# Projection phase: splitting the next tile's activations in the last unit of a trip, moving the RMS statistic ahead, and issuing weight loads before stores

A Trainium2 kernel in raw Bass, reviewed for correctness before it was run.

## The reference

~~~python
import jax, jax.numpy as jnp
from jax import lax
import numpy as np
D_MODEL = 1024
BATCH = 1
SEQ = 2048
DEPTH = 1
DEC_BATCH = 1
DEC_SEQ = 32
PAST_LEN = 512
CHUNK = 64
PAST_CHUNKS = 8
ATT_WINDOW = PAST_CHUNKS * CHUNK
BAND = ATT_WINDOW + CHUNK
MIX_W = D_MODEL
ATT_W = MIX_W // 2
CONV_W = MIX_W - ATT_W
HEAD_DIM = 64
N_HEADS = ATT_W // HEAD_DIM
REL_CLIP = 128
N_REL = 2 * REL_CLIP + 1
CONV_WIDTH = 31
CONV_HIST = CONV_WIDTH - 1
D_FF = -(-8 * D_MODEL // (3 * 256)) * 256
PLE_DIM = 256
IN_COLS = 3 * ATT_W + 2 * CONV_W
EPS = 1e-6
NEG = -1e30
kernel_name = 'hybrid_chunk_attn_conformer_conv_step'
def rms_norm(x, g):
    xf = x.astype(jnp.float32)
    y = xf * lax.rsqrt(jnp.mean(xf * xf, axis=-1, keepdims=True) + EPS)
    return (y * g.astype(jnp.float32)).astype(x.dtype)
def layer_norm(x, g, b):
    xf = x.astype(jnp.float32)
    mu = jnp.mean(xf, axis=-1, keepdims=True)
    xc = xf - mu
    y = xc * lax.rsqrt(jnp.mean(xc * xc, axis=-1, keepdims=True) + EPS)
    return (y * g.astype(jnp.float32) + b.astype(jnp.float32)).astype(x.dtype)
def project_mix_inputs(h, g_mix, w_in, q_gain, k_gain):
    u = rms_norm(h, g_mix)
    z = u @ w_in
    q, k, v, a, b = jnp.split(z, [ATT_W, 2 * ATT_W, 3 * ATT_W, 3 * ATT_W + CONV_W], axis=-1)
    shp = h.shape[:-1] + (N_HEADS, HEAD_DIM)
    q = rms_norm(q.reshape(shp), q_gain)
    k = rms_norm(k.reshape(shp), k_gain)
    v = v.reshape(shp)
    glu = a * jax.nn.sigmoid(b)
    return q, k, v, glu
def band_attend(q, k, v, q_pos, k_pos, rel_bias):
    s = jnp.einsum('nqhd,nkhd->nhqk', q.astype(jnp.float32), k.astype(jnp.float32)) * (HEAD_DIM ** -0.5)
    dist = q_pos[:, None] - k_pos[None, :]
    bias = rel_bias.astype(jnp.float32)[:, jnp.clip(dist, -REL_CLIP, REL_CLIP) + REL_CLIP]
    qc = (q_pos // CHUNK)[:, None]
    kc = (k_pos // CHUNK)[None, :]
    mask = (k_pos[None, :] >= 0) & (kc <= qc) & (kc >= qc - PAST_CHUNKS)
    s = jnp.where(mask, s + bias, NEG)
    p = jax.nn.softmax(s, axis=-1).astype(v.dtype)
    return jnp.einsum('nhqk,nkhd->nqhd', p, v)
def prompt_attention(q, k, v, rel_bias):
    n, s = q.shape[0], q.shape[1]
    n_chunks = s // CHUNK
    pad = jnp.zeros((n, ATT_WINDOW, N_HEADS, HEAD_DIM), k.dtype)
    kp = jnp.concatenate([pad, k], axis=1)
    vp = jnp.concatenate([pad, v], axis=1)
    def one_chunk(c):
        start = c * CHUNK
        qc = lax.dynamic_slice_in_dim(q, start, CHUNK, axis=1)
        kc = lax.dynamic_slice_in_dim(kp, start, BAND, axis=1)
        vc = lax.dynamic_slice_in_dim(vp, start, BAND, axis=1)
        q_pos = start + jnp.arange(CHUNK)
        k_pos = start - ATT_WINDOW + jnp.arange(BAND)
        return band_attend(qc, kc, vc, q_pos, k_pos, rel_bias)
    out = lax.map(one_chunk, jnp.arange(n_chunks))
    return jnp.moveaxis(out, 0, 1).reshape(n, s, ATT_W)
def conv_module_tail(glu, hist, conv_w, conv_b, ln_g, ln_b):
    xp = jnp.concatenate([hist, glu], axis=1)
    y = lax.conv_general_dilated(xp, conv_w[:, None, :], (1,), 'VALID',
                                 dimension_numbers=('NWC', 'WIO', 'NWC'),
                                 feature_group_count=CONV_W)
    y = y + conv_b
    return jax.nn.silu(layer_norm(y, ln_g, ln_b))
def finish_layer(h, att, cv, p, w_out, g_ffn, w_gate_up, w_down, g_ple, w_ple_gate, w_ple_proj):
    h = h + jnp.concatenate([att, cv], axis=-1) @ w_out
    u = rms_norm(h, g_ffn)
    gate, up = jnp.split(u @ w_gate_up, 2, axis=-1)
    h = h + (jax.nn.silu(gate) * up) @ w_down
    g = jax.nn.sigmoid(rms_norm(h, g_ple) @ w_ple_gate)
    return h + g * (p @ w_ple_proj)
def setup_inputs(seed: int = 0) -> dict:
    key = jax.random.key(seed)
    ks = jax.random.split(key, 23)
    rows = min(ATT_WINDOW, PAST_LEN)
    def nrm(k, shape, scale):
        return jax.random.normal(k, shape, jnp.float32) * scale
    return {
        'x_prompt': nrm(ks[0], (BATCH, SEQ, D_MODEL), 1.0),
        'x_sample': nrm(ks[1], (DEC_BATCH, DEC_SEQ, D_MODEL), 1.0),
        'p_prompt': nrm(ks[2], (DEPTH, BATCH, SEQ, PLE_DIM), 1.0),
        'p_sample': nrm(ks[3], (DEPTH, DEC_BATCH, DEC_SEQ, PLE_DIM), 1.0),
        'cache_k': nrm(ks[4], (DEPTH, DEC_BATCH, rows, N_HEADS, HEAD_DIM), 1.0),
        'cache_v': nrm(ks[5], (DEPTH, DEC_BATCH, rows, N_HEADS, HEAD_DIM), 0.5),
        'state_conv': nrm(ks[6], (DEPTH, DEC_BATCH, CONV_HIST, CONV_W), 0.5),
        'g_mix': 1.0 + nrm(ks[7], (DEPTH, D_MODEL), 0.02),
        'w_in': nrm(ks[8], (DEPTH, D_MODEL, IN_COLS), D_MODEL ** -0.5),
        'q_gain': 1.0 + nrm(ks[9], (DEPTH, HEAD_DIM), 0.02),
        'k_gain': 1.0 + nrm(ks[10], (DEPTH, HEAD_DIM), 0.02),
        'rel_bias': nrm(ks[11], (DEPTH, N_HEADS, N_REL), 0.1),
        'conv_w': nrm(ks[12], (DEPTH, CONV_WIDTH, CONV_W), CONV_WIDTH ** -0.5),
        'conv_b': nrm(ks[13], (DEPTH, CONV_W), 0.01),
        'conv_ln_g': 1.0 + nrm(ks[14], (DEPTH, CONV_W), 0.02),
        'conv_ln_b': nrm(ks[15], (DEPTH, CONV_W), 0.01),
        'w_out': nrm(ks[16], (DEPTH, MIX_W, D_MODEL), MIX_W ** -0.5),
        'g_ffn': 1.0 + nrm(ks[17], (DEPTH, D_MODEL), 0.02),
        'w_gate_up': nrm(ks[18], (DEPTH, D_MODEL, 2 * D_FF), D_MODEL ** -0.5),
        'w_down': nrm(ks[19], (DEPTH, D_FF, D_MODEL), D_FF ** -0.5),
        'g_ple': 1.0 + nrm(ks[20], (DEPTH, D_MODEL), 0.02),
        'w_ple_gate': nrm(ks[21], (DEPTH, D_MODEL, D_MODEL), D_MODEL ** -0.5),
        'w_ple_proj': nrm(ks[22], (DEPTH, PLE_DIM, D_MODEL), PLE_DIM ** -0.5),
    }
def reference(x_prompt, x_sample, p_prompt, p_sample, cache_k, cache_v, state_conv,
              g_mix, w_in, q_gain, k_gain, rel_bias, conv_w, conv_b, conv_ln_g, conv_ln_b,
              w_out, g_ffn, w_gate_up, w_down, g_ple, w_ple_gate, w_ple_proj):
    hp, hs = x_prompt, x_sample
    n_p, s_p = x_prompt.shape[0], x_prompt.shape[1]
    n_s, l_s = x_sample.shape[0], x_sample.shape[1]
    keep_p = min(ATT_WINDOW, s_p)
    rows_s = cache_k.shape[2]
    kp_l, vp_l, cp_l, ks_l, vs_l, cs_l = [], [], [], [], [], []
    for i in range(DEPTH):
        q, k, v, glu = project_mix_inputs(hp, g_mix[i], w_in[i], q_gain[i], k_gain[i])
        att = prompt_attention(q, k, v, rel_bias[i])
        hist0 = jnp.zeros((n_p, CONV_HIST, CONV_W), glu.dtype)
        cv = conv_module_tail(glu, hist0, conv_w[i], conv_b[i], conv_ln_g[i], conv_ln_b[i])
        hp_next = finish_layer(hp, att, cv, p_prompt[i], w_out[i], g_ffn[i], w_gate_up[i],
                               w_down[i], g_ple[i], w_ple_gate[i], w_ple_proj[i])
        kp_l.append(k[:, s_p - keep_p:])
        vp_l.append(v[:, s_p - keep_p:])
        cp_l.append(glu[:, s_p - CONV_HIST:])
        hp = hp_next
        q, k, v, glu = project_mix_inputs(hs, g_mix[i], w_in[i], q_gain[i], k_gain[i])
        k_all = jnp.concatenate([cache_k[i], k], axis=1)
        v_all = jnp.concatenate([cache_v[i], v], axis=1)
        q_pos = PAST_LEN + jnp.arange(l_s)
        k_pos = PAST_LEN - rows_s + jnp.arange(rows_s + l_s)
        att = band_attend(q, k_all, v_all, q_pos, k_pos, rel_bias[i]).reshape(n_s, l_s, ATT_W)
        cv = conv_module_tail(glu, state_conv[i], conv_w[i], conv_b[i], conv_ln_g[i], conv_ln_b[i])
        hs_next = finish_layer(hs, att, cv, p_sample[i], w_out[i], g_ffn[i], w_gate_up[i],
                               w_down[i], g_ple[i], w_ple_gate[i], w_ple_proj[i])
        ks_l.append(k_all[:, l_s:])
        vs_l.append(v_all[:, l_s:])
        conv_all = jnp.concatenate([state_conv[i], glu], axis=1)
        cs_l.append(conv_all[:, l_s:])
        hs = hs_next
    new_k_prompt = jnp.stack(kp_l)
    new_v_prompt = jnp.stack(vp_l)
    new_conv_prompt = jnp.stack(cp_l)
    new_k_sample = jnp.stack(ks_l)
    new_v_sample = jnp.stack(vs_l)
    new_conv_sample = jnp.stack(cs_l)
    return (hp, hs, new_k_prompt, new_v_prompt, new_conv_prompt, new_k_sample, new_v_sample, new_conv_sample)
_drawn_inputs = setup_inputs
def setup_inputs(seed=0):
    import zlib
    import numpy as np
    out = dict(_drawn_inputs(seed))
    spreads = {}
    factors = {'q_gain': 31.469,
     'rel_bias': 8.0,
     'conv_b': 7.398,
     'conv_ln_g': 6.148,
     'conv_ln_b': 25.997,
     'g_ffn': 4.444,
     'g_ple': 64.0}
    for name, (base, spread) in spreads.items():
        noise = np.random.default_rng([zlib.crc32(name.encode()), seed]).standard_normal(out[name].shape)
        drawn = base * np.exp(spread * noise) if base else spread * noise
        out[name] = __import__('jax').numpy.asarray(drawn.astype(out[name].dtype))
    for name, factor in factors.items():
        out[name] = (out[name] * factor).astype(out[name].dtype)
    return out
~~~

## The kernel before

This version passed the check below.

Parts that the change does not touch are left out, as marked.

~~~python
from contextlib import ExitStack
import concourse.bass as bass
from concourse import mybir
F32 = mybir.dt.float32
F32R = mybir.dt.float32r
ACT = mybir.ActivationFunctionType
ALU = mybir.AluOpType
AX = mybir.AxisListType
P = 128
D = 1024
SEQ, DEC = 2048, 32
NT = SEQ + DEC
NB = 5
N = NT // NB
KD = D // P
AW = 512
CT = AW // P
HEADS, HD = 8, 64
CHUNK, PAST = 64, 512
TAPS, HIST = 31, 30
FF = 2816
KF = FF // P
PLE = 256
KP = PLE // P
EPS = 1e-6
NEG = -1e30
TG = 104
NG = N // TG
V_GMIX, V_GFFN, V_GPLE, V_GQ, V_GK, V_CB, V_LG, V_LB, V_CW = 0, 8, 16, 24, 25, 26, 30, 34, 38
NVEC = V_CW + CT * TAPS
GPAD = HIST + SEQ + HIST + DEC
CW = 32
NCH = N // CW
EXT = 767
def build(nc, t):
    with ExitStack() as ctx:
        def sb(name, shape, dt=F32, until=None):
            return (until or ctx).enter_context(nc.sbuf_tensor(name, shape, dt))
        def dram(name, shape, dt):
            return nc.dram_tensor(name, shape, dt, kind="Internal").ap()
# ... lines 41 to 64 left out
def constants(nc, t, c, s):
    with ExitStack() as ctx:
        vec_in, raw_in, passed, cleared, filled, shaped, zeroed, high, low = (
            ctx.enter_context(nc.semaphore(n)) for n in (
                "vec_in", "raw_in", "passed", "cleared", "filled", "shaped", "zeroed", "high", "low"))
        raw = ctx.enter_context(nc.sbuf_tensor("k_raw", [P, 2, CT * PAST], F32))
        hi, lo = (ctx.enter_context(nc.sbuf_tensor(n, [P, 2, CT * PAST], F32R)) for n in ("k_hi", "k_lo"))
        zero = ctx.enter_context(nc.sbuf_tensor("k_zero", [P, CT, HIST], F32))
# ... lines 73 to 75 left out
        def _(sp):
            sp.dma_start(raw[:, 0, :], t["ckT"]).then_inc(raw_in, 16)
            sp.dma_start(raw[:, 1, :], t["cvT"]).then_inc(raw_in, 16)
            sp.dma_start(c["vec"][:, :], t["vec"]).then_inc(vec_in, 16)
            sp.dma_start(t["o_ck"], t["ck_rows"]).then_inc(passed, 16)
            sp.dma_start(t["o_cv"], t["cv_rows"]).then_inc(passed, 16)
# ... lines 82 to 84 left out
            for q, name in enumerate("kv"):
                sp.wait_ge(high, q + 1)
                sp.dma_start(s["c" + name + "h"], hi[:, q, :].bitcast(F32)).then_inc(passed, 16)
                sp.wait_ge(low, q + 1)
# ... lines 89 to 91 left out
        def _(act):
            act.wait_ge(raw_in, 32)
            for q in range(2):
                nc.scalar.activation(hi[:, q, :], raw[:, q, :], ACT.Copy).then_inc(high, 1)
        @block.vector
        def _(dve):
# ... lines 98 to 107 left out
            for q in range(2):
                dve.wait_ge(high, q + 1)
                nc.vector.tensor_tensor(lo[:, q, :], raw[:, q, :], hi[:, q, :].bitcast(F32), ALU.subtract).then_inc(low, 1)
        @block.gpsimd
        def _(pool):
# ... lines 113 to 122 left out
            nc.gpsimd.affine_select(out=c["selT"][:, :, :], in_=c["selT"][:, :, :], compare_op=ALU.is_ge,
                                    fill=0.0, base=HD - 1, pattern=[[-P, 8], [-1, P]], channel_multiplier=HD)
def passes(nc, out, w, u, kts, first, last):
    mm = None
    for n, (kw, ku) in enumerate(kts):
# ... lines 128 to 131 left out
class WeightRing:
    def __init__(self, nc, ctx, tag, kmax):
        self.nc = nc
        self.raw = ctx.enter_context(nc.sbuf_tensor(f"{tag}w_raw", [P, 2, kmax, P], F32))
        self.hi = ctx.enter_context(nc.sbuf_tensor(f"{tag}w_hi", [P, 2, kmax, P], F32R))
        self.lo = ctx.enter_context(nc.sbuf_tensor(f"{tag}w_lo", [P, 2, kmax, P], F32R))
        self.loaded = [ctx.enter_context(nc.semaphore(f"{tag}w_loaded{i}")) for i in range(2)]
        self.hi_done = ctx.enter_context(nc.semaphore(f"{tag}w_hi_done"))
        self.lo_done = ctx.enter_context(nc.semaphore(f"{tag}w_lo_done"))
        self.used = ctx.enter_context(nc.semaphore(f"{tag}w_used"))
    def load(self, sp, src, slot, kts):
        sp.dma_start(self.raw[:, slot, 0:kts, :].rearrange("p k c -> p (k c)"), src).then_inc(self.loaded[slot], 16)
    def high(self, act, v, pair, slot, kts):
        act.wait_ge(self.loaded[slot], pair * 16 + 16)
        act.wait_ge(self.used, v + 1)
        self.nc.scalar.activation(self.hi[:, slot, 0:kts, :], self.raw[:, slot, 0:kts, :],
                                  ACT.Copy).then_inc(self.hi_done, 1)
    def low(self, pool, v, slot, kts):
        pool.wait_ge(self.hi_done, v + 1)
        self.nc.gpsimd.tensor_tensor(self.lo[:, slot, 0:kts, :], self.raw[:, slot, 0:kts, :],
                                     self.hi[:, slot, 0:kts, :].bitcast(F32), ALU.subtract).then_inc(self.lo_done, 1)
def wrapped(b):
    return (b + 1) % NB
def project(nc, t, c, s):
    NU = 20
    QK, VU, GU = 8, 8, 12
    FIN = 10
    with ExitStack() as ctx:
        def sb(name, shape, dt=F32):
            return ctx.enter_context(nc.sbuf_tensor("a_" + name, shape, dt))
        def ps(name, shape):
            return ctx.enter_context(nc.psum_tensor("a_" + name, shape, F32))
        def sem(name):
            return ctx.enter_context(nc.semaphore("a_" + name))
# ... lines 166 to 171 left out
        zqk = sb("zqk", [P, QK, N])
        zsq = sb("zsq", [P, 2, N])
        sd16, r16 = sb("sd16", [16, N]), sb("r16", [16, N])
        zn = sb("zn", [P, 2, N])
        znh, znl = sb("znh", [P, 2, N], F32R), sb("znl", [P, 2, N], F32R)
        z = sb("z", [P, 2, N])
        vt = sb("vt", [TG, NG, AW])
        vh, vl = sb("vh", [TG, NG, AW], F32R), sb("vl", [TG, NG, AW], F32R)
        sig = sb("sig", [P, N])
        glu = sb("glu", [P, 2, N])
        acc = ps("acc", [P, 2, 512])
        ps_rs = ps("ps_rs", [P, 512])
        ps_ss = ps("ps_ss", [P, 512])
        ps_bc = ps("ps_bc", [P, 2, 512])
        ps_vt = ps("ps_vt", [P, 2, 512])
        x_in, x_hi, x_lo, x_sq, x_sum = sem("x_in"), sem("x_hi"), sem("x_lo"), sem("x_sq"), sem("x_sum")
        rs_mm, rs_sd, rs = sem("rs_mm"), sem("rs_sd"), sem("rs")
        z_out, z_sq = sem("z_out"), sem("z_sq")
        ss_mm, ss_sd, ss_r = sem("ss_mm"), sem("ss_sd"), sem("ss_r")
        bc_mm, zn_out, znh_out, znl_out = sem("bc_mm"), sem("zn_out"), sem("znh_out"), sem("znl_out")
        v_tr, v_out, vh_out, vl_out = sem("v_tr"), sem("v_out"), sem("vh_out"), sem("vl_out")
        sig_out, glu_out = sem("sig_out"), sem("glu_out")
        st_qk = [sem("st_q"), sem("st_k")]
        st_v = sem("st_v")
        st_glu = [sem("st_g0"), sem("st_g1")]
        vec = c["vec"]
        def weights(sp, i):
            m = i % NU
            ring.load(sp, t["w_in"][m * P:(m + 1) * P, :], i % 2, KD)
        block = ctx.enter_context(nc.Block())
        @block.sync
        def _(sp):
            sp.dma_start(x[:, :, :].rearrange("p k n -> p (k n)"), t["x"][0:P, :]).then_inc(x_in, 16)
            weights(sp, 0)
            weights(sp, 1)
            for i in range(2, 4):
                sp.wait_ge(ring.lo_done, i - 1)
                weights(sp, i)
            sp.sem_inc(st_v, 48)
            for q in range(2):
                sp.sem_inc(st_qk[q], (32, 48)[q])
                sp.sem_inc(st_glu[q], 32)
            with sp.Fori(0, NB) as b:
                for i in range(NU):
                    if i == 2:
                        sp.wait_ge(x_hi, b * KD + KD)
                        sp.wait_ge(x_lo, b * KD + KD)
                        sp.dma_start(x[:, :, :].rearrange("p k n -> p (k n)"),
                                     t["x"][bass.ds(wrapped(b) * P, P), :]).then_inc(x_in, 16)
                    if FIN <= i < FIN + QK:
                        j = i - FIN
                        m, q = j // 2, j % 2
                        rows = slice(m * P, (m + 1) * P)
                        sp.wait_ge(znl_out, b * QK + (j + 1))
                        sp.dma_start(s["qk"[q] + "h"][rows, bass.ds(b * N, N)], znh[:, q, :].bitcast(F32)).then_inc(st_qk[q], 16)
                        sp.dma_start(s["qk"[q] + "l"][rows, bass.ds(b * N, N)], znl[:, q, :].bitcast(F32)).then_inc(st_qk[q], 16)
                        if q:
                            sp.dma_start(t["o_k"][rows, bass.ds(b * N, N)], zn[:, q, :]).then_inc(st_qk[q], 16)
                    if i == VU + CT:
                        sp.wait_ge(vl_out, b * CT + CT)
                        for dst, src in ((t["o_v"], vt[:, :, :]), (s["vh"], vh[:, :, :].bitcast(F32)),
                                         (s["vl"], vl[:, :, :].bitcast(F32))):
                            sp.dma_start(dst[bass.ds(b * N, N), :].rearrange("(g p) d -> p g d", p=TG),
                                         src).then_inc(st_v, 16)
                    if i > GU and i % 2:
                        m = (i - GU) // 2
                        sp.wait_ge(glu_out, b * CT + (m + 2))
                        rows, cut = slice(m * P, (m + 1) * P), N - DEC
                        sp.dma_start(t["o_g"][rows, bass.ds(b * N + HIST, cut)],
                                     glu[:, m % 2, 0:cut]).then_inc(st_glu[m % 2], 16)
                        sp.dma_start(t["o_g"][rows, bass.ds(b * N + (b >> 2) * HIST + (HIST + cut), DEC)],
                                     glu[:, m % 2, cut:N]).then_inc(st_glu[m % 2], 16)
                    sp.wait_ge(ring.lo_done, b * NU + (i + 3))
                    weights(sp, i + 4)
            for q in range(2):
                sp.wait_ge(ring.loaded[q], 16 * (NU * NB // 2 + 2))
                sp.wait_ge(st_qk[q], (32, 48)[q] * (1 + NB * CT))
                sp.wait_ge(st_glu[q], 32 * (1 + 2 * NB))
            sp.wait_ge(x_in, 16 * (NB + 1))
            sp.wait_ge(st_v, 48 * (NB + 1))
        @block.scalar
        def _(act):
            def square_x(n_in):
                act.wait_ge(x_in, n_in)
                nc.scalar.activation(xsq[:, :, :], x[:, :, :], ACT.Square).then_inc(x_sq, 1)
            square_x(16)
            ring.high(act, 0, 0, 0, KD)
            ring.high(act, 1, 0, 1, KD)
            with act.Fori(0, NB) as b:
                act.wait_ge(x_in, b * 16 + 16)
                act.wait_ge(ring.used, b * NU + 2)
                for k in range(KD):
                    nc.scalar.activation(uh[:, k, :], x[:, k, :], ACT.Identity,
                                         scale=vec[:, V_GMIX + k:V_GMIX + k + 1]).then_inc(x_hi, 1)
                for i in range(NU):
                    ring.high(act, b * NU + (i + 2), b * (NU // 2) + (i + 2) // 2, i % 2, KD)
                    if i == 0:
                        act.wait_ge(rs_mm, b + 1)
                        nc.scalar.activation(sd[:, :], ps_rs[:, 0:N], ACT.Sqrt, scale=1.0 / D,
                                             bias=c["eps"][:, :]).then_inc(rs_sd, 1)
                    if i == 4:
                        square_x(b * 16 + 32)
                    if i < QK:
                        act.wait_ge(z_out, b * NU + (i + 3))
                        if i >= 2:
                            act.wait_ge(ss_mm, b * QK + (i - 1))
                        nc.scalar.activation(zsq[:, i % 2, :], zqk[:, i, :], ACT.Square).then_inc(z_sq, 1)
                    if i == QK:
                        act.wait_ge(ss_mm, b * QK + QK)
                        nc.scalar.activation(sd16[:, :], ps_ss[0:16, 0:N], ACT.Sqrt, scale=1.0 / HD,
                                             bias=c["eps"][0:16, :]).then_inc(ss_sd, 1)
                    if VU < i <= VU + CT:
                        m = i - 1 - VU
                        act.wait_ge(v_tr, b * CT + (m + 1))
                        act.wait_ge(st_v, b * 48 + 48)
                        nc.scalar.activation(vh[:, :, m * P:(m + 1) * P],
                                             ps_vt[0:TG, m % 2, :].rearrange("p (g d) -> p g d", g=NG),
                                             ACT.Copy).then_inc(vh_out, 1)
                    if FIN <= i < FIN + QK:
                        j = i - FIN
                        q = j % 2
                        act.wait_ge(zn_out, b * QK + (j + 1))
                        nc.scalar.activation(znh[:, q, :], zn[:, q, :], ACT.Copy).then_inc(znh_out, 1)
                    if i > GU and i % 2:
                        m = (i - GU) // 2
                        act.wait_ge(z_out, b * NU + (i + 3))
                        nc.scalar.activation(sig[:, :], z[:, 1, :], ACT.Sigmoid).then_inc(sig_out, 1)
        @block.gpsimd
        def _(pool):
            ring.low(pool, 0, 0, KD)
            ring.low(pool, 1, 1, KD)
            with pool.Fori(0, NB) as b:
                for i in range(NU):
                    ring.low(pool, b * NU + (i + 2), i % 2, KD)
        @block.vector
        def _(dve):
            def sum_x(n):
                dve.wait_ge(x_sq, n)
                nc.vector.tensor_reduce(out=ssum[:, :], in_=xsq[:, :, :].rearrange("p k n -> p n k"),
                                        axis=AX.X, op=ALU.add).then_inc(x_sum, 1)
            sum_x(1)
            dve.sem_inc(z_out, 2)
            dve.sem_inc(glu_out, 1)
            with dve.Fori(0, NB) as b:
                for k in range(KD):
                    dve.wait_ge(x_hi, b * KD + (k + 1))
                    nc.vector.scalar_tensor_tensor(ul[:, k, :], x[:, k, :], vec[:, V_GMIX + k:V_GMIX + k + 1],
                                                   uh[:, k, :].bitcast(F32), ALU.mult, ALU.subtract).then_inc(x_lo, 1)
                for i in range(NU):
                    if i == 0:
                        dve.wait_ge(rs_sd, b + 1)
                        dve.wait_ge(z_out, b * NU + 2)
                        nc.vector.reciprocal(rstd[:, :], sd[:, :]).then_inc(rs, 1)
                        dve.wait_ge(rs, b + 1)
                    if i == 5:
                        sum_x(b + 2)
                    dve.wait_ge(ring.used, b * NU + (i + 3))
                    if i == VU or (i >= GU and i % 2 == 0):
                        dve.wait_ge(glu_out, b * CT + (max(i - GU, 0) // 2 + 1))
                    dst = zqk[:, i, :] if i < QK else z[:, i % 2, :]
                    nc.vector.tensor_tensor(dst, acc[:, i % 2, 0:N], rstd[:, :], ALU.mult).then_inc(z_out, 1)
                    if i == QK:
                        dve.wait_ge(ss_sd, b + 1)
                        nc.vector.reciprocal(r16[:, :], sd16[:, :]).then_inc(ss_r, 1)
                    if VU < i <= VU + CT:
# ... lines 337 to 341 left out
                        nc.vector.tensor_tensor(vl[:, :, cols], tr, vh[:, :, cols].bitcast(F32),
                                                ALU.subtract).then_inc(vl_out, 1)
                    if FIN <= i < FIN + QK:
                        j = i - FIN
                        q = j % 2
                        gain = vec[:, V_GK:V_GK + 1] if q else c["gq8"][:, :]
                        dve.wait_ge(bc_mm, b * QK + (j + 1))
                        dve.wait_ge(st_qk[q], (b * CT + (j // 2 + 1)) * (32, 48)[q])
                        nc.vector.scalar_tensor_tensor(zn[:, q, :], zqk[:, j, :], gain, ps_bc[:, q, 0:N],
                                                       ALU.mult, ALU.mult).then_inc(zn_out, 1)
                        dve.wait_ge(zn_out, b * QK + (j + 1))
                        dve.wait_ge(znh_out, b * QK + (j + 1))
                        nc.vector.tensor_tensor(znl[:, q, :], zn[:, q, :], znh[:, q, :].bitcast(F32),
                                                ALU.subtract).then_inc(znl_out, 1)
                    if i > GU and i % 2:
                        m = (i - GU) // 2
                        dve.wait_ge(sig_out, b * CT + (m + 1))
                        dve.wait_ge(z_out, b * NU + (i + 3))
                        dve.wait_ge(st_glu[m % 2], b * 64 + 32 * (m // 2 + 1))
                        nc.vector.tensor_tensor(glu[:, m % 2, :], z[:, 0, :], sig[:, :],
                                                ALU.mult).then_inc(glu_out, 1)
        @block.tensor
        def _(pe):
            pe.sem_inc(ring.used, 2)
            with pe.Fori(0, NB) as b:
                for i in range(NU):
                    pe.wait_ge(ring.lo_done, b * NU + (i + 1))
                    pe.wait_ge(z_out, b * NU + (i + 1))
                    w = [lambda k: ring.hi[:, i % 2, k, :], lambda k: ring.lo[:, i % 2, k, :]]
                    u = [lambda k: uh[:, k, :], lambda k: ul[:, k, :]]
                    if i == 0:
                        for k in range(KD):
                            pe.wait_ge(x_lo, b * KD + (k + 1))
                            mm = passes(nc, acc[:, 0, 0:N], w, u, [(k, k)], k == 0, k == KD - 1)
                    else:
                        mm = passes(nc, acc[:, i % 2, 0:N], w, u, [(k, k) for k in range(KD)], True, True)
                    mm.then_inc(ring.used, 1)
                    if i == 0:
                        pe.wait_ge(x_sum, b + 1)
                        nc.tensor.matmul(ps_rs[:, 0:N], c["ones"][:, :], ssum[:, :], start=True,
                                         stop=True).then_inc(rs_mm, 1)
                    if 1 <= i <= QK:
                        j = i - 1
                        pe.wait_ge(z_sq, b * QK + (j + 1))
                        nc.tensor.matmul(ps_ss[0:16, 0:N], c["sel"][:, j, :], zsq[:, j % 2, :], start=j == 0,
                                         stop=j == QK - 1).then_inc(ss_mm, 1)
                    if VU < i <= VU + CT:
                        m = i - 1 - VU
                        pe.wait_ge(z_out, b * NU + (i + 2))
                        if m >= 2:
                            pe.wait_ge(vl_out, b * CT + (m - 1))
                        for g in range(NG):
                            tr = nc.tensor.transpose(ps_vt[0:TG, m % 2, g * P:(g + 1) * P],
                                                     z[:, (i - 1) % 2, g * TG:(g + 1) * TG], c["ident"][:, :])
                        tr.then_inc(v_tr, 1)
                    if FIN <= i < FIN + QK:
                        j = i - FIN
                        pe.wait_ge(ss_r, b + 1)
                        if j >= 2:
                            pe.wait_ge(zn_out, b * QK + (j - 1))
                        nc.tensor.matmul(ps_bc[:, j % 2, 0:N], c["selT"][:, j, :], r16[:, :], start=True,
                                         stop=True).then_inc(bc_mm, 1)
def attend(nc, t, c, s):
    PQ, GT, WIN, PW = P, 6, 6 * P, 5 * P
    UG = 2 * HEADS
    HP = HEADS // 2
    with ExitStack() as ctx:
        def sb(name, shape, dt=F32):
            return ctx.enter_context(nc.sbuf_tensor("b_" + name, shape, dt))
        def ps(name, shape):
            return ctx.enter_context(nc.psum_tensor("b_" + name, shape, F32))
        def sem(name):
            return ctx.enter_context(nc.semaphore("b_" + name))
# ... lines 415 to 439 left out
        FIRST = [{"g": g, "slot": g % 2, "pairs": [pair(j, 4 - 2 * g) for j in range(2)]} for g in range(2)]
        SAMPLE = {"g": 8, "slot": 0,
# ... lines 442 to 473 left out
        def _(sp):
# ... lines 475 to 496 left out
            G = 2 * PQ
            load_q(0, 0, G)
            load_window(FIRST[0])
            ext = t["ext"]
            sp.dma_start(bias[:, :, :], bass.AP(ext.tensor, P - 1, [[EXT - 1, P], [P * EXT, HEADS], [1, PW]])).then_inc(bias_in, 16)
            for ch in range(NCH):
                gw_load(sp, t, c["gw"], 0, ch, gw_in)
# ... lines 504 to 530 left out
        def _(pool):
# ... lines 532 to 534 left out
            for ct in range(CT):
                yc = y[:, ct, :].rearrange("p (a b) -> p a b", b=CW)
                w0 = V_CW + ct * TAPS
                nc.gpsimd.tensor_scalar(yc, gw[:, ct, :, 0:CW], vec[:, w0:w0 + 1],
                                        vec[:, V_CB + ct:V_CB + ct + 1], ALU.mult, ALU.add).then_inc(cv_step, 1)
            for k in range(1, TAPS):
                for ct in range(CT):
# ... lines 542 to 545 left out
                    nc.gpsimd.tensor_scalar(tc, gw[:, ct, :, k:k + CW], vec[:, wk:wk + 1], 0.0,
                                            ALU.mult, ALU.add).then_inc(cv_step, 1)
                    pool.wait_ge(cv_step, CT + 2 * n + 1)
                    nc.gpsimd.tensor_tensor(yc, yc, tc, ALU.add).then_inc(cv_step, 1)
                    n += 1
        @block.vector
        def _(dve):
            dve.wait_ge(bias_in, 16)
            nc.vector.memset(bias[0:CHUNK, :, PW - CHUNK:PW], NEG).then_inc(masked, 1)
            nc.vector.memset(bias[CHUNK:P, :, 0:CHUNK], NEG).then_inc(masked, 1)
            def run(groups, n0, k0, g0):
                us = units(groups)
# ... lines 558 to 573 left out
                def normalise(i):
# ... lines 575 to 581 left out
                    nc.vector.tensor_scalar(pr[0:mq, q, 0:w], pr[0:mq, q, 0:w], rinv[0:mq, q:q + 1], None,
                                            ALU.mult).then_inc(pn_done, 1)
                def low(i):
                    u = us[i]
# ... lines 586 to 614 left out
        def _(act):
            def run(groups, n0, k0, g0):
# ... lines 617 to 619 left out
                def exp(i):
# ... lines 621 to 623 left out
                    nc.scalar.activation(pr[0:mq, q, 0:w], pr[0:mq, q, 0:w], ACT.Exp, scale=-1.0,
                                         bias=nmx[0:mq, q:q + 1], accum_out=rsum[0:mq, q:q + 1]).then_inc(ex_done, 1)
                def high(i):
                    u = us[i]
                    act.wait_ge(tr_done, n0 + (i + 1))
# ... lines 629 to 656 left out
        def _(pe):
            def run(groups, n0, k0, g0):
                us = units(groups)
                per = len(us) // (HP * len(groups))
                def scores(i):
# ... lines 662 to 671 left out
                    for a in range(2):
                        keys = slice(at + a * half, at + (a + 1) * half)
                        for j, (qt, kt) in enumerate(((qh, kh), (qh, kl), (ql, kh))):
                            mm = nc.tensor.matmul(ps_s[0:mq, i % 2, a, 0:half], qt[part, ct, q0:q0 + mq],
                                                  kt[part, sl, ct, keys], start=j == 0, stop=j == 2)
                    mm.then_inc(qk_done, 1)
                def transposes(i):
                    u = us[i]
# ... lines 680 to 683 left out
                    for k, wd in enumerate(u["keys"]):
                        mm = nc.tensor.transpose(ps_t[0:wd, k * P:k * P + mq], pr[0:mq, i % 2, k * P:k * P + wd],
                                                 c["ident"][0:mq, 0:mq])
                    mm.then_inc(tr_done, 1)
                def values(k, part):
                    u = us[k * per]
# ... lines 690 to 703 left out
                    if part == per - 1:
                        mm.then_inc(pv_done, 1)
                scores(0)
                scores(1)
# ... lines 708 to 716 left out
def finish(nc, t, c, s):
    OU, HF = 8, KF // 2
    HU = 2 * HF + KD
    GU = [OU, OU + HU]
    DU = [g + 2 * HF for g in GU]
    E0 = OU + 2 * HU
    NU = E0 + KD
    KE = KD + KP
    T0 = KF + KD
    NTAP = CT * TAPS
    with ExitStack() as ctx:
        def sb(name, shape, dt=F32):
            return ctx.enter_context(nc.sbuf_tensor("c_" + name, shape, dt))
        def ps(name, shape):
            return ctx.enter_context(nc.psum_tensor("c_" + name, shape, F32))
        def sem(name):
            return ctx.enter_context(nc.semaphore("c_" + name))
# ... lines 734 to 769 left out
        def ktiles(u):
            return {"out": KD, "gu": KD, "down": HF, "ple": KE}[place(u)[0]]
        def weights(sp, u):
            kind, half, m = place(u)
            if kind == "out":
# ... lines 775 to 803 left out
        def x_load(sp, b, m):
            sp.dma_start(h[:, m, :], t["x"][bass.ds(b * P, P), m * N:(m + 1) * N]).then_inc(x_in[m], 16)
        def p_load(sp, b):
            sp.dma_start(p[:, :, :].rearrange("p k n -> p (k n)"), t["p"][bass.ds(b * P, P), :]).then_inc(p_in, 16)
        @block.sync
        def _(sp):
# ... lines 810 to 815 left out
            for u in range(2, 4):
                sp.wait_ge(ring.lo_done, u - 1)
                weights(sp, u)
            for q in range(2):
                sp.sem_inc(stored[q], 16)
            def step(b, u):
# ... lines 822 to 829 left out
                if u == DU[0] + 3:
                    sp.wait_ge(ring.used, b * NU + (OU + 2))
                    mix_load(sp, wrapped(b))
                    sp.wait_ge(p_lo, b + 1)
                    p_load(sp, wrapped(b))
                sp.wait_ge(ring.lo_done, b * NU + (u + 3))
                if u == 0:
                    sp.wait_ge(tap, b * NTAP + 1)
                weights(sp, (u + 4) % NU)
            def fstep(b, half, f):
                for j in range(2):
                    sp.wait_ge(ring.lo_done, b * NU + f * 2 + (GU[half] + j + 3))
                    ring.load(sp, t["w_gu"][bass.ds(f * (2 * P) + (half * 2 * HF + 4 + j) * P, P), :], j, KD)
            with sp.Fori(0, NB) as b:
# ... lines 844 to 847 left out
            for m in range(KD):
                sp.wait_ge(x_in[m], 16 * (NB + 1))
            sp.wait_ge(mix_in, 32 * (NB + 1))
            sp.wait_ge(p_in, 16 * (NB + 1))
        @block.scalar
        def _(act):
            ring.high(act, 0, 0, 0, KD)
            ring.high(act, 1, 0, 1, KD)
            def tail(n, stage):
# ... lines 857 to 859 left out
                elif stage == "sd":
                    act.wait_ge(cv_mm, n * 2 + 2)
                    nc.scalar.activation(csd[:, :], ps_c[:, 0:N], ACT.Sqrt, scale=1.0 / AW, bias=c["eps"][:, :]).then_inc(cv_sd, 1)
                elif stage == "high":
                    act.wait_ge(cv_out, n + 1)
                    nc.scalar.activation(mh[:, CT:KD, :], cx[:, :, :], ACT.Copy).then_inc(cv_hi, 1)
                else:
                    act.wait_ge(cv_xn, n * CT + (stage + 1))
                    gain, off = (vec[:, v + stage:v + stage + 1] for v in (V_LG, V_LB))
                    nc.scalar.activation(cx[:, stage, :], y[:, stage, :], ACT.Identity, scale=gain, bias=off).then_inc(cv_aff, 1)
                    act.wait_ge(cv_aff, n * (2 * CT) + (2 * stage + 1))
                    nc.scalar.activation(y[:, stage, :], y[:, stage, :], ACT.Sigmoid, scale=gain, bias=off).then_inc(cv_aff, 1)
            def tile_out(b, u, n, m, gain):
                act.wait_ge(left, b * NU + (u + 3))
                nc.scalar.activation(uh[:, m, :], h[:, m, :], ACT.Identity,
                                     scale=vec[:, gain + m:gain + m + 1]).then_inc(u_hi, 1)
                if m == 0:
                    if n:
                        act.wait_ge(n_mm, b * 2 + 1)
                    nc.scalar.activation(ssum[:, :], h[:, m, :], ACT.Square).then_inc(sq_out, 1)
                else:
                    if m >= 2:
                        act.wait_ge(sum_out, b * 14 + (n // KD * 7 + m - 1))
                    nc.scalar.activation(sq[:, :], h[:, m, :], ACT.Square).then_inc(sq_out, 1)
            def norm(b, i):
                act.wait_ge(n_mm, b * 2 + (i + 1))
                nc.scalar.activation(sd[:, :], ps_n[:, 0:N], ACT.Sqrt, scale=1.0 / D, bias=c["eps"][:, :]).then_inc(n_sd, 1)
            def step(b, u):
                v = u + 2
# ... lines 889 to 936 left out
        def _(dve):
            dve.sem_inc(left, 2)
            dve.sem_inc(tap, 1)
            def tail(n, stage):
# ... lines 941 to 943 left out
                elif stage == "center":
                    dve.wait_ge(cv_mm, n * 2 + 1)
                    for ct in range(CT):
                        nc.vector.scalar_tensor_tensor(y[:, ct, :], ps_c[:, 0:N], -1.0 / AW, y[:, ct, :],
                                                       ALU.mult, ALU.add).then_inc(cv_xc, 1)
                elif stage == "sum2":
                    dve.wait_ge(cv_sq, n + 1)
                    nc.vector.tensor_reduce(out=csum[:, :], in_=cx[:, :, :].rearrange("p c n -> p n c"),
                                            axis=AX.X, op=ALU.add).then_inc(cv_sum, 1)
                elif stage == "scale":
# ... lines 954 to 956 left out
                    for ct in range(CT):
                        nc.vector.tensor_tensor(y[:, ct, :], y[:, ct, :], crs[:, :], ALU.mult).then_inc(cv_xn, 1)
                elif stage == "swish":
                    dve.wait_ge(cv_aff, n * (2 * CT) + 2 * CT)
                    nc.vector.tensor_tensor(cx[:, :, :], cx[:, :, :], y[:, :, :], ALU.mult).then_inc(cv_out, 1)
                else:
                    dve.wait_ge(cv_hi, n + 1)
                    nc.vector.tensor_tensor(ml[:, CT:KD, :], cx[:, :, :], mh[:, CT:KD, :].bitcast(F32),
                                            ALU.subtract).then_inc(cv_lo, 1)
            def taps(b, k, n):
                for ct in range(CT):
                    yc = y[:, ct, :].rearrange("p (a b) -> p a b", b=CW)
                    dve.wait_ge(tap, b * NTAP + (n * CT + ct - CT + 2))
                    nc.vector.scalar_tensor_tensor(
                        yc, gw[:, ct, :, bass.ds(k, CW)], vec[:, bass.ds(k + (V_CW + ct * TAPS), 1)], yc,
                        ALU.mult, ALU.add).then_inc(tap, 1)
            def first_tap(b):
                dve.wait_ge(gw_in, b * (16 * NCH) + 16 * NCH)
# ... lines 975 to 979 left out
            def tile_out(b, u, n, m, gain):
                dve.wait_ge(left, b * NU + (u + 3))
                dve.wait_ge(u_hi, b * (2 * KD) + (n + m + 1))
                nc.vector.scalar_tensor_tensor(ul[:, m, :], h[:, m, :], vec[:, gain + m:gain + m + 1],
                                               uh[:, m, :].bitcast(F32), ALU.mult, ALU.subtract).then_inc(u_lo, 1)
                if m:
                    dve.wait_ge(sq_out, b * (2 * KD) + (n + m + 1))
                    if m >= 2:
                        dve.wait_ge(sum_out, b * 14 + (n // KD * 7 + m - 1))
                    nc.vector.tensor_tensor(ssum[:, :], ssum[:, :], sq[:, :], ALU.add).then_inc(sum_out, 1)
            def norm(b, i):
                dve.wait_ge(n_sd, b * 2 + (i + 1))
                nc.vector.reciprocal(rstd[:, :], sd[:, :]).then_inc(n_r, 1)
            def step(b, u):
                kind, half, m = place(u)
                if kind == "ple":
                    if m == 0:
                        norm(b, 1)
                    dve.wait_ge(ring.used, b * NU + (u + 3))
                    dve.wait_ge(n_r, b * 2 + 2)
                    nc.vector.tensor_tensor(g[:, :], acc[:, m % 2, 0:N], rstd[:, :], ALU.mult).then_inc(left, 1)
                    dve.wait_ge(sig_out, b * T0 + (KF + m + 1))
                    nc.vector.tensor_tensor(up[:, :], acc_p[:, m % 2, 0:N], sig[:, :], ALU.mult).then_inc(e_out, 1)
                    dve.wait_ge(e_out, b * KD + (m + 1))
                    dve.wait_ge(stored[m % 2], b * (8 * KD) + 16 * (m // 2 + 1))
                    nc.vector.tensor_tensor(yo[:, m % 2, :], up[:, :], h[:, m, :], ALU.add).then_inc(y_out, 1)
                else:
                    dve.wait_ge(ring.used, b * NU + (u + 3))
                    if kind == "out":
                        dve.wait_ge(x_in[m], b * 16 + 16)
                    nc.vector.tensor_tensor(h[:, m, :], acc[:, u % 2, 0:N], h[:, m, :], ALU.add).then_inc(left, 1)
                    if kind == "out":
                        tile_out(b, u, 0, m, V_GFFN)
# ... lines 1013 to 1016 left out
                if u == 4:
                    dve.wait_ge(p_hi, b + 1)
                    nc.vector.tensor_tensor(pl[:, :, :], p[:, :, :], ph[:, :, :].bitcast(F32), ALU.subtract).then_inc(p_lo, 1)
                if u == OU - 1:
                    norm(b, 0)
# ... lines 1022 to 1029 left out
            def fstep(b, half, f):
                n, u = half * HF, GU[half]
                dve.wait_ge(n_r, b * 2 + 1)
                dve.wait_ge(ring.used, b * NU + f * 2 + (u + 3))
                nc.vector.tensor_tensor(g[:, :], acc[:, 0, 0:N], rstd[:, :], ALU.mult).then_inc(left, 1)
                dve.wait_ge(sig_out, b * T0 + f + (n + 1))
# ... lines 1036 to 1052 left out
        def _(pe):
# ... lines 1054 to 1056 left out
            U = [lambda k: uh[:, k, :], lambda k: ul[:, k, :]]
            M = [lambda k: mh[:, k, :], lambda k: ml[:, k, :]]
            H = [lambda k: hh[:, k, :], lambda k: hl[:, k, :]]
            E = [lambda k: ph[:, k, :], lambda k: pl[:, k, :]]
            ALL = [(k, k) for k in range(KD)]
# ... lines 1062 to 1125 left out
def kernel(x_prompt, x_sample, p_prompt, p_sample, cache_k, cache_v, state_conv, g_mix, w_in, q_gain, k_gain,
# ... lines 1127 to 1146 left out
    ins = {
# ... lines 1148 to 1159 left out
        "vec": np.concatenate([
            columns(g_mix), columns(g_ffn), columns(g_ple),
            np.tile(a(q_gain)[0], 2)[:, None], np.tile(a(k_gain)[0], 2)[:, None],
            columns(conv_b), columns(conv_ln_g), columns(conv_ln_b),
            a(conv_w)[0].reshape(TAPS, CT, P).transpose(2, 1, 0).reshape(P, CT * TAPS)], 1),
        "ext": np.tile(np.concatenate([np.repeat(a(rel_bias)[0, :, 256:257], PAST, 1),
# ... lines 1166 to 1171 left out
    for name, v in ins.items():
        arrays["in_" + name] = np.ascontiguousarray(v)
        t[name] = nc.dram_tensor("in_" + name, v.shape, F32, kind="ExternalInput").ap()
    for name, shape in outs.items():
        t[name] = nc.dram_tensor(name, shape, F32, kind="ExternalOutput").ap()
# ... lines 1177 to 1186 left out
~~~

## The change

The change removes the stall at the head of each trip of `project`. The hi/lo split of the next x tile moves from the start of the trip into the last unit of the trip before, k-tile by k-tile behind the matmuls, and a new semaphore `u_read` releases each k-tile but the last, which `ring.used` releases. The ones-matmul and square root for the next tile's RMS move to unit 8 of the preceding trip, with tile 0 handled before the loop. The sync engine issues the next weight load before a unit's stores, so that the ring is not held up by output traffic.

~~~diff
--- before.py
+++ after.py
@@ -183,8 +183,9 @@
         ps_rs = ps("ps_rs", [P, 512])
         ps_ss = ps("ps_ss", [P, 512])
         ps_bc = ps("ps_bc", [P, 2, 512])
         ps_vt = ps("ps_vt", [P, 2, 512])
+        u_read = sem("u_read")
         x_in, x_hi, x_lo, x_sq, x_sum = sem("x_in"), sem("x_hi"), sem("x_lo"), sem("x_sq"), sem("x_sum")
         rs_mm, rs_sd, rs = sem("rs_mm"), sem("rs_sd"), sem("rs")
         z_out, z_sq = sem("z_out"), sem("z_sq")
         ss_mm, ss_sd, ss_r = sem("ss_mm"), sem("ss_sd"), sem("ss_r")
@@ -217,8 +218,10 @@
                         sp.wait_ge(x_hi, b * KD + KD)
                         sp.wait_ge(x_lo, b * KD + KD)
                         sp.dma_start(x[:, :, :].rearrange("p k n -> p (k n)"),
                                      t["x"][bass.ds(wrapped(b) * P, P), :]).then_inc(x_in, 16)
+                    sp.wait_ge(ring.lo_done, b * NU + (i + 3))
+                    weights(sp, i + 4)
                     if FIN <= i < FIN + QK:
                         j = i - FIN
                         m, q = j // 2, j % 2
                         rows = slice(m * P, (m + 1) * P)
@@ -240,10 +243,8 @@
                         sp.dma_start(t["o_g"][rows, bass.ds(b * N + HIST, cut)],
                                      glu[:, m % 2, 0:cut]).then_inc(st_glu[m % 2], 16)
                         sp.dma_start(t["o_g"][rows, bass.ds(b * N + (b >> 2) * HIST + (HIST + cut), DEC)],
                                      glu[:, m % 2, cut:N]).then_inc(st_glu[m % 2], 16)
-                    sp.wait_ge(ring.lo_done, b * NU + (i + 3))
-                    weights(sp, i + 4)
             for q in range(2):
                 sp.wait_ge(ring.loaded[q], 16 * (NU * NB // 2 + 2))
                 sp.wait_ge(st_qk[q], (32, 48)[q] * (1 + NB * CT))
                 sp.wait_ge(st_glu[q], 32 * (1 + 2 * NB))
@@ -253,23 +254,33 @@
         def _(act):
             def square_x(n_in):
                 act.wait_ge(x_in, n_in)
                 nc.scalar.activation(xsq[:, :, :], x[:, :, :], ACT.Square).then_inc(x_sq, 1)
+            def split_x(k):
+                nc.scalar.activation(uh[:, k, :], x[:, k, :], ACT.Identity,
+                                     scale=vec[:, V_GMIX + k:V_GMIX + k + 1]).then_inc(x_hi, 1)
+            def sqrt_rs(n):
+                act.wait_ge(rs_mm, n)
+                nc.scalar.activation(sd[:, :], ps_rs[:, 0:N], ACT.Sqrt, scale=1.0 / D,
+                                     bias=c["eps"][:, :]).then_inc(rs_sd, 1)
+            ring.high(act, 0, 0, 0, KD)
+            act.wait_ge(x_in, 16)
+            for k in range(KD):
+                split_x(k)
+            ring.high(act, 1, 0, 1, KD)
             square_x(16)
-            ring.high(act, 0, 0, 0, KD)
-            ring.high(act, 1, 0, 1, KD)
+            sqrt_rs(1)
             with act.Fori(0, NB) as b:
-                act.wait_ge(x_in, b * 16 + 16)
-                act.wait_ge(ring.used, b * NU + 2)
-                for k in range(KD):
-                    nc.scalar.activation(uh[:, k, :], x[:, k, :], ACT.Identity,
-                                         scale=vec[:, V_GMIX + k:V_GMIX + k + 1]).then_inc(x_hi, 1)
                 for i in range(NU):
+                    if i == NU - 1:
+                        act.wait_ge(x_in, b * 16 + 32)
+                        for k in range(KD):
+                            if k < KD - 1:
+                                act.wait_ge(u_read, b * (KD - 1) + (k + 1))
+                            else:
+                                act.wait_ge(ring.used, b * NU + (i + 3))
+                            split_x(k)
                     ring.high(act, b * NU + (i + 2), b * (NU // 2) + (i + 2) // 2, i % 2, KD)
-                    if i == 0:
-                        act.wait_ge(rs_mm, b + 1)
-                        nc.scalar.activation(sd[:, :], ps_rs[:, 0:N], ACT.Sqrt, scale=1.0 / D,
-                                             bias=c["eps"][:, :]).then_inc(rs_sd, 1)
                     if i == 4:
                         square_x(b * 16 + 32)
                     if i < QK:
                         act.wait_ge(z_out, b * NU + (i + 3))
@@ -279,8 +290,9 @@
                     if i == QK:
                         act.wait_ge(ss_mm, b * QK + QK)
                         nc.scalar.activation(sd16[:, :], ps_ss[0:16, 0:N], ACT.Sqrt, scale=1.0 / HD,
                                              bias=c["eps"][0:16, :]).then_inc(ss_sd, 1)
+                        sqrt_rs(b + 2)
                     if VU < i <= VU + CT:
                         m = i - 1 - VU
                         act.wait_ge(v_tr, b * CT + (m + 1))
                         act.wait_ge(st_v, b * 48 + 48)
@@ -308,17 +320,22 @@
             def sum_x(n):
                 dve.wait_ge(x_sq, n)
                 nc.vector.tensor_reduce(out=ssum[:, :], in_=xsq[:, :, :].rearrange("p k n -> p n k"),
                                         axis=AX.X, op=ALU.add).then_inc(x_sum, 1)
+            def split_x(n, k):
+                dve.wait_ge(x_hi, n + (k + 1))
+                nc.vector.scalar_tensor_tensor(ul[:, k, :], x[:, k, :], vec[:, V_GMIX + k:V_GMIX + k + 1],
+                                               uh[:, k, :].bitcast(F32), ALU.mult, ALU.subtract).then_inc(x_lo, 1)
+            for k in range(KD):
+                split_x(0, k)
             sum_x(1)
             dve.sem_inc(z_out, 2)
             dve.sem_inc(glu_out, 1)
             with dve.Fori(0, NB) as b:
-                for k in range(KD):
-                    dve.wait_ge(x_hi, b * KD + (k + 1))
-                    nc.vector.scalar_tensor_tensor(ul[:, k, :], x[:, k, :], vec[:, V_GMIX + k:V_GMIX + k + 1],
-                                                   uh[:, k, :].bitcast(F32), ALU.mult, ALU.subtract).then_inc(x_lo, 1)
                 for i in range(NU):
+                    if i == NU - 1:
+                        for k in range(KD):
+                            split_x(b * KD + KD, k)
                     if i == 0:
                         dve.wait_ge(rs_sd, b + 1)
                         dve.wait_ge(z_out, b * NU + 2)
                         nc.vector.reciprocal(rstd[:, :], sd[:, :]).then_inc(rs, 1)
@@ -362,8 +379,12 @@
                                                 ALU.mult).then_inc(glu_out, 1)
         @block.tensor
         def _(pe):
             pe.sem_inc(ring.used, 2)
+            def sum_x(n):
+                pe.wait_ge(x_sum, n)
+                nc.tensor.matmul(ps_rs[:, 0:N], c["ones"][:, :], ssum[:, :], start=True, stop=True).then_inc(rs_mm, 1)
+            sum_x(1)
             with pe.Fori(0, NB) as b:
                 for i in range(NU):
                     pe.wait_ge(ring.lo_done, b * NU + (i + 1))
                     pe.wait_ge(z_out, b * NU + (i + 1))
@@ -372,15 +393,18 @@
                     if i == 0:
                         for k in range(KD):
                             pe.wait_ge(x_lo, b * KD + (k + 1))
                             mm = passes(nc, acc[:, 0, 0:N], w, u, [(k, k)], k == 0, k == KD - 1)
+                    elif i == NU - 1:
+                        for k in range(KD):
+                            mm = passes(nc, acc[:, i % 2, 0:N], w, u, [(k, k)], k == 0, k == KD - 1)
+                            if k < KD - 1:
+                                mm.then_inc(u_read, 1)
                     else:
                         mm = passes(nc, acc[:, i % 2, 0:N], w, u, [(k, k) for k in range(KD)], True, True)
                     mm.then_inc(ring.used, 1)
-                    if i == 0:
-                        pe.wait_ge(x_sum, b + 1)
-                        nc.tensor.matmul(ps_rs[:, 0:N], c["ones"][:, :], ssum[:, :], start=True,
-                                         stop=True).then_inc(rs_mm, 1)
+                    if i == QK:
+                        sum_x(b + 2)
                     if 1 <= i <= QK:
                         j = i - 1
                         pe.wait_ge(z_sq, b * QK + (j + 1))
                         nc.tensor.matmul(ps_ss[0:16, 0:N], c["sel"][:, j, :], zsq[:, j % 2, :], start=j == 0,
~~~

## The check

The check is the build for the chip, then a run in the instruction-level simulator with its race detector on. The run must end, and the outputs must be finite and agree with the reference within bounds. The ways it can end:

A. it passes
B. a data race: two accesses to the same memory (SBUF, PSUM or DRAM) that nothing orders, a PSUM bank conflict among them
C. a semaphore race: a wait that different increments can meet, or an increment or clear that is not ordered with a wait and can change what the wait sees
D. deadlock or hang: instructions wait on each other for ever, whether the build finds the cycle, the simulator stops, or the run times out
E. NaN or inf turns up in an output or on the way
F. wrong values: finite, but they differ from the reference by more than the check allows
G. a read of memory that was never written or still holds another tile's data, or an access out of bounds
H. the build refuses the kernel: no space, an operand or instruction that the hardware rules do not allow, or a check of the builder such as low-precision accumulation
I. the chip stops the program with an error

## The review, before the run

**uh/ul reuse (new overlap).** PE reads `uh[:, k, :]` and `ul[:, k, :]` in unit 19 while ACT and DVE rewrite them.
- For k<7, ACT waits `u_read >= b*7 + k+1`. PE adds seven per trip, each on the last matmul of that k, and matmuls complete in order.
- For k=7, ACT waits `ring.used >= b*20+22`. The semaphore starts at 2 and gains 20 per trip, so it reaches that value exactly when unit 19 ends.
- DVE writes `ul[k]` only after `x_hi >= b*8+8+k+1`, which follows ACT's wait.
- PE unit 0 of trip b needs `x_lo >= b*8+k+1`. The prologue supplies 8 and each trip 8 more, so counts match. The last trip leaves 8 unused increments, harmless: `x_sum` already ended with one before.

**x overwritten by the next load.** This place deserves the least trust. SP at i==2 waits only for `x_hi` and `x_lo`. In the prologue both can now complete before `square_x(16)`, which also reads x, so for trip 0 those waits no longer cover that read. What closes it is SP's `ring.lo_done >= 3` at i=0. Pool's third `low` needs `hi_done >= 3`, which is ACT's `ring.high` for v=2, issued after `square_x(16)` and `sqrt_rs(1)`. For later tiles the square runs at i==4 and the split at i==19 of the same trip, so the `x_hi` wait covers it.

**RMS chain.**
- xsq: ACT rewrites it at i==4. It has already passed `sqrt_rs(b+1)`, hence `rs_mm`, `x_sum` and DVE's read.
- ssum: DVE rewrites it at i==5, after `rs_sd >= b+1` at i==0, which implies PE's matmul finished.
- sd: ACT rewrites it at i==8. Its earlier wait on `z_out` puts DVE's reciprocal first.
- ps_rs: PE rewrites it at i==8. `lo_done` and `z_sq` put ACT past its previous read. The bank is its own: 2+1+1+2+2 = 8 banks.
- The interleaved ps_rs matmul cannot disturb the open ps_ss group, since `start` acts on one bank only (the Trainium skill, "PSUM — Partial Sum Buffer").
- Tile numbering: `sqrt_rs(1)` is tile 0, and `sqrt_rs(b+2)` feeds trip b+1, which waits `rs_sd >= b+2`. Correct.

**Edges removed from the trip head.** Buffers that might have leaned on them were checked.
- zqk: ACT's reads finish before its i==8 `sqrt_rs`, and DVE waits on that at the next i==0.
- zsq, ps_ss, sd16, ps_vt, ps_bc, sig and the stores keep their own waits.
- acc bank 1 in unit 19 still waits `z_out >= b*20+20`.

**Deadlock.**
- Prologue: ACT split, then DVE split; ACT square, DVE sum, PE ones-matmul, ACT square root. There is no backward edge, and `pe.sem_inc(ring.used, 2)` comes first.
- Unit 8: PE waits `x_sum >= b+2`, which needs DVE i=5, ACT i=4 and SP's load at i=2. All lie earlier. PE does the sum before the eighth `ss_mm`, and ACT waits for `ss_mm` then `rs_mm`.
- Unit 19: ACT waits on PE unit 19, which needs weight v=19 (ACT's `high` at i=17) and the DVE result of unit 17. DVE's split waits only on ACT. No cycle.
- ACT's `x_in >= b*16+32` at b=4 is 96, which six loads supply.

**SP reorder.** The load into raw slot i%2 still waits `lo_done >= b*20+i+3`, so unit i+2's raw data is consumed. That wait needs ACT iteration i, which depends only on stores from earlier SP iterations: `st_qk` from i-2, `st_glu` from four units back or the previous trip, `st_v` from the previous trip. Final `loaded` counts remain 52 per slot.

**Accumulation and numerics.** Unit 19 calls `passes` per k with `k == 0` and `k == KD - 1`, as unit 0 already did. Arithmetic and operand types are unchanged. No new SBUF or PSUM is taken, only one semaphore.

Chances: A 90%, B 4%, C 1%, D 2%, E 0.5%, F 1%, G 0.5%, H 0.5%, I 0.5%.

Forecast: A

## The result

The version passed the check.

## Which parts matter

Each of these was run through the same check:

- the change without its part at lines 257 to 283 (from `square_x(16)`) of the kernel before: deadlocked ("DeadlockException: Deadlock detected! / simulate(): machine quiescent with 14 timeline(s) still parked — deadlock: /   core 0 I-1026: parked on SemWait { wait: SyncWait { sync_type: semaphore, id: 116, ant_name: Some("a_x_hi"), wait_mode: sem_ge_reg, wait_value: None, wait_reg: Some("DVE_tmp_1023") }, receive_overhead_ns: 7 }")
- the change without its part at lines 376 to 382 (from `else:`) of the kernel before: failed with a data race ("PsumBankConflict: PSUM bank conflict (core 0): PE WRITE(a_ps_rs) and the earlier Activation READ(a_ps_rs) both use PSUM bank 2, partitions 0-31, and nothing orders them: the earlier instruction is Activation instruction #14 and engine PE is only synchronized with Activation instructions through #13. Two engines may not access one 2048-byte PSUM bank within the same 32-partition quadrant at the same time, reads included and whether or not their bytes overlap (here partitions 0-127 on Activation and 0-127 on PE): the bank is one single-ported RAM per parti")

## Why

The change moves work across trips on several engines at once, so each moved access needs an order of its own.

**uh and ul rewritten during unit 19.** PE still reads these tiles while ACT and DVE write the next tile's split.
- For k below 7, ACT holds each write behind `act.wait_ge(u_read, b * (KD - 1) + (k + 1))`. PE raises `u_read` on the last matmul of that k, seven times a trip, so the factor `KD - 1` matches.
- For k = 7, `ring.used` starts at 2 and gains 20 per trip. It reaches `b * NU + (i + 3)` = 20b + 22 when unit 19 ends.
- DVE writes `ul` only behind `x_hi`, and therefore behind the same releases.
- With `b * KD` in place of `b * (KD - 1)`, trip 1's k = 6 would wait for 15 while only 14 ever arrive by then, and the kernel would hang (by count, not run).

**ACT and DVE must move together.** The run with the old ACT stream decides this.
- In DVE's code the waiter, `x_hi >= 8b + 9`, stands at i = 19 before that unit's product.
- In ACT's old code the split that gives the ninth increment stands at the head of trip 1. Before it, at i = 19 of trip 0, stands the wait `z_out >= 22`, which only DVE's unit-19 product meets.
- DVE waits for ACT's next trip and ACT waits for DVE's product. The tool reported a parked wait on `a_x_hi` with `sem_ge_reg`. DVE's only `x_hi` wait that depends on the loop variable is the one at i = 19. By count it blocks in trip 0.

**ps_rs.** In the full change, PE writes this bank once before the loop and then at i = 8.
- The write in trip b waits for `lo_done >= 20b + 9`. Through Pool that implies ACT's `ring.high` at i = 6, which ACT issues after its previous `sqrt_rs`.
- With the old PE part back, the new `sum_x(1)` still runs, and the old ones-matmul runs again at i = 0 of trip 0. The latest ACT instruction that PE is ordered behind there is `square_x(16)`, through the `x_sum` chain; `lo_done` and `x_lo` reach earlier ones. `sqrt_rs(1)` comes after it.
- The tool named that pair of accesses: ACT #14 unordered, PE synchronised through #13. Two activations in `constants`, two `ring.high`, eight splits and one square make 13. The square root is the fourteenth, if the numbering counts activations from `constants` on.
- That version also lacks the `u_read` increments that ACT waits for. Its `rs_mm` would reach 2 from tile 0 alone, so `sqrt_rs(2)` could use tile 0's statistic. The race stopped the run first; neither was run.

**x overwritten at i = 2.** In the prologue `square_x(16)` now follows the splits, so `x_hi` and `x_lo` no longer cover its read in trip 0. SP has already waited for `lo_done >= 3` at i = 0. Pool's third `low` needs ACT's third `ring.high`, which follows `sqrt_rs(1)`. That square root waits on `rs_mm`, hence on `x_sum` and on `x_sq`. For later tiles the split at i = 19 follows the square at i = 4 on the same engine.

**ssum and sd.** DVE rewrites `ssum` at i = 5, after `rs_sd >= b + 1`, so PE has read it. ACT rewrites `sd` at i = 8, after `z_out` waits that only products later than the reciprocal can meet.

**What the evidence does not settle.** One run takes out ACT's whole share, the other PE's share except its prologue `sum_x(1)`. They show that the streams must agree, not that `u_read` alone is needed. The SP reorder, the DVE part and the prologue were not taken out separately. No timing is shown.

## On a chip

The pass does not show whether the stall at the head of each trip shrinks on a chip: no timing is given, and the gain intended from SP's new order of loads and stores is one of time. Unit 19's accumulation uses the same start and stop pattern as unit 0 did before, which rests on the code; no run on a chip is shown.

## The review in hindsight

The forecast was right. A useful step, which neither run tests, was to treat the x overwrite as the least trusted place. The review saw that `x_hi` and `x_lo` no longer cover `square_x(16)` in trip 0, and then found the order elsewhere: "Pool's third `low` needs `hi_done >= 3`, which is ACT's `ring.high` for v=2, issued after `square_x(16)` and `sqrt_rs(1)`."

Two other steps match the runs. "DVE's split waits only on ACT. No cycle." is the edge that closes into a cycle when ACT's split stays at the head of the trip. The ps_rs line, "`lo_done` and `z_sq` put ACT past its previous read", gives the order that the ones-matmul at i = 0 lacked in the race. The counts for `u_read`, `ring.used` and `x_in` hold when counted again. No real flaw was found.

## What to carry to other kernels

When a consumer's wait moves into the previous trip, see that the work it waits for comes before it there on every engine of the chain: here one engine left at the old place gave a deadlock, and another gave an unordered PSUM access. When a prologue copy of an instruction is added, check that the in-loop original does not repeat the prologue's work in the first trip, because the second write may reach a bank that another engine is reading. When instructions are reordered within an engine, list the waits that used to cover the moved read and find the chain that covers it now.
